# A change to a kernel

A Trainium2 kernel in raw Bass. Each change is traced through the code before it is run; then its result is given, and at the end why.

## The inputs

From the reference program:

~~~python
D_MODEL = 1024
BATCH = 1
SEQ = 512
DEPTH = 1
HEAD_DIM = 64
D_MIX = D_MODEL
D_CONV = D_MIX // 2
D_ATTN = D_MIX - D_CONV
N_HEADS = D_ATTN // HEAD_DIM
CONV_WIDTH = 3
DILATED_BRANCHES = ((128, 1), (512, 4), (2048, 16))
BLOCK = 128
D_FF = ((-(-8 * D_MODEL // 3) + 255) // 256) * 256
D_IN = 3 * D_CONV + 3 * D_ATTN
EPS = 1e-6
SSM_WIDTH = D_MODEL // 2
SSM_GROUP = 16
SSM_GROUPS = SSM_WIDTH // SSM_GROUP
SSM_STATE = 64
SSM_CHUNK_MAX = 512
DT_MIN = 1e-3
DT_MAX = 1e-1
ATTN_HEADS = 8
ATTN_WIDTH = ATTN_HEADS * HEAD_DIM
IDX_HEADS = 8
IDX_DIM = 64
IDX_SCALE = (IDX_HEADS * IDX_DIM) ** -0.5
TOPK_MAX = 256
Q_BLOCK = 128
RMS_EPS = 1e-6
IN_WIDTHS = (
    SSM_WIDTH,
    SSM_WIDTH,
    ATTN_WIDTH,
    HEAD_DIM,
    HEAD_DIM,
    ATTN_WIDTH,
    IDX_HEADS * IDX_DIM,
    IDX_DIM,
    IDX_HEADS,
    D_MODEL,
    D_MODEL,
)
IN_COLS = sum(IN_WIDTHS)
IN_SPLITS = tuple(int(s) for s in np.cumsum(IN_WIDTHS)[:-1])
_drawn_inputs = setup_inputs
def setup_inputs(seed=0):
    out = dict(first_inputs(seed))
    for name, value in second_inputs(seed + 1).items():
        if name != "x":
            out[name + "_2"] = value
    return out
def setup_inputs(seed=0):
    import zlib
    import numpy as np
    out = dict(_drawn_inputs(seed))
    spreads = {}
    factors = {'norm_g_2': 8.0,
     'b_mod_2': 8.0,
     'a_re_2': 64.0,
     'a_im_2': 64.0,
     'b_re_2': 64.0,
     'b_im_2': 64.0,
     'c_re_2': 64.0,
     'c_im_2': 64.0,
     'log_dt_2': 64.0,
     'b_glu_2': 57.596}
    for name, (base, spread) in spreads.items():
        noise = np.random.default_rng([zlib.crc32(name.encode()), seed]).standard_normal(out[name].shape)
        drawn = base * np.exp(spread * noise) if base else spread * noise
        out[name] = __import__('jax').numpy.asarray(drawn.astype(out[name].dtype))
    for name, factor in factors.items():
        out[name] = (out[name] * factor).astype(out[name].dtype)
    return out
~~~

## The kernel

This version passes the check below. Parts that the changes do not touch are left out, as marked.

~~~python
import concourse.bass as bass
from concourse import mybir
from contextlib import ExitStack
import numpy as np
F32 = mybir.dt.float32
F32R = mybir.dt.float32r
I32 = mybir.dt.int32
ALU = mybir.AluOpType
ACT = mybir.ActivationFunctionType
AX = mybir.AxisListType
P = 128
S = 512
TB = S // P
D = 1024
KD = D // P
HALF = D // 2
KH = HALF // P
HD = 64
NPAIR = 4
# ... lines 20 to 26 left out
IDX_SCALE = float((8 * 64) ** -0.5)
G2, NST, GP = 32, 64, 16
NCH = G2 * NST // P
# ... lines 30 to 40 left out
N_IX = N_KV + 2
N_S5 = N_IX + 2 * NPAIR
# ... lines 43 to 47 left out
OFF = [0, 512, 896, 1152, 1280]
V_GMIX, V_CONV, V_GCONV, V_GATT, V_GFFN, V_C, V_NG, V_BMOD, V_BGLU, V_DSK, V_FG, V_GQ, V_GK = \
    0, 8, 20, 24, 28, 36, 44, 52, 76, 84, 88, 96, 97
NV1 = 98
W_ARE, W_AIM, W_LDT = 0, 16, 32
NV2 = 48
C_ID, C_DG, C_BD, C_M1, C_END = 0, 128, 256, 384, 896
# ... lines 55 to 65 left out
class Steps:
    def __init__(self, eng, sem):
        self.eng, self.sem, self.base, self.k, self.i, self.per = eng, sem, 0, 0, None, 0
    def mark(self, ins):
        ins.then_inc(self.sem, 1)
        self.k += 1
        return self.k
    def need(self, k=None):
        k = self.k if k is None else k
        self.eng.wait_ge(self.sem, self.base + k if self.i is None else self.i * self.per + (self.base + k))
# ... lines 76 to 80 left out
def program(nc, io):
    (x, g_mix, w_in, conv_w, g_q, g_k, g_conv_out, g_attn_out, w_out, g_ffn, w_gate, w_up, w_down,
     c_2, norm_g_2, w_mod_2, b_mod_2, w_in_2, a_re_2, a_im_2, b_re_2, b_im_2, c_re_2, c_im_2,
     d_skip_2, log_dt_2, w_glu_2, b_glu_2, w_a_o_2, w_b_o_2, w_out_2, final_g_2, consts) = io[:-1]
    out = io[-1]
    e_dram = nc.dram_tensor("rotations", [NCH, P, 2, S], F32, kind="Internal").ap()
    with ExitStack() as ctx:
        base = (nc.sbuf_base + 63) // 64 * 64
        top = [base]
        def at(name, shape, dt=F32, off=None):
            size = 4 * int(np.prod(shape[1:]))
            if off is None:
                off = top[0]
                top[0] += (size + 31) // 32 * 32
            return nc.alloc_sbuf_tensor_at(name, shape, dt, offset=off)
        def sem(name):
            return ctx.enter_context(nc.semaphore(name))
        PB = [ctx.enter_context(nc.psum_tensor(f"bank{b}", [P, S], F32)) for b in range(8)]
        SB, TBANK, OB = (PB[4], PB[5]), (PB[6], PB[2]), PB[7]
        xT = at("xT", [P, KD, S])
        hH, hL = at("hH", [P, KD, S], F32R), at("hL", [P, KD, S], F32R)
# ... lines 102 to 104 left out
        cst = at("cst", [P, C_M1])
        vec, svec = at("vec", [P, NV1]), at("svec", [P, NV2])
        ones = at("ones", [P, P])
        epst = at("epst", [P, 1])
        csil, mod, gs = at("csil", [P, KD]), at("mod", [P, 3 * KD]), at("gs", [P, KD])
        mx, nmx, rs, rinv = (at(n, [P, 8]) for n in ("mx", "nmx", "rs", "rinv"))
        sm = at("sm", [P, 24])
        sp = at("sp", [P, 20, NCH])
        spi = at("spi", [P, NCH], I32)
        hbg, ldt = at("hbg", [P, KH]), at("ldt", [P, 2])
        m8 = at("m8", [P, 3, 8])
# ... lines 116 to 122 stand in the diff
            at(n, [P, S], F32, A0 + 2048 * j) for j, n in enumerate(names))
        cuP = at("cuP", [P, S + 2], F32, A0 + 2048 * 13)
        mixH, mixL = at("mixH", [P, KD, S], F32R, A0 + 32768), at("mixL", [P, KD, S], F32R, A0 + 49152)
        macc = at("macc", [P, 3 * D], F32, A0 + 65536)
        mraw = [at(f"mraw{s}", [P, D], F32, A0 + 77824 + 4096 * s) for s in range(2)]
        ssc, ssa = at("ssc", [P, S], F32, A0 + 86016), at("ssa", [P, S], F32, A0 + 88064)
        rc, ra = at("rc", [P, S], F32, A0), at("ra", [P, S], F32, A0 + 2048)
        nt1, nt2 = at("nt1", [P, S], F32, A0 + 4096), at("nt2", [P, S], F32, A0 + 6144)
        wo1, wo2 = at("wo1", [P, S], F32, A0 + 8192), at("wo2", [P, S], F32, A0 + 10240)
# ... lines 132 to 152 left out
        r1, gt, ut, sg, a32, sqx = (at(n, [P, S], F32, B0 + 26624 + 2048 * j) for j, n in
# ... lines 154 to 164 left out
        kvraw, kiraw = at("kvraw", [P, S], F32, B0), at("kiraw", [P, S], F32, B0 + 2048)
        xaS = at("xaS", [P, S], F32, B0 + 20480)
        mask1 = at("mask1", [P, S], F32, B0 + 40960)
        pw = at("pw", [P, 2, LEVELS, NCH], F32, B0 + 43008)
# ... lines 169 to 176 stand in the diff
        gfree = [sem(f"gfree{s}") for s in range(2)]
# ... lines 178 to 186 stand in the diff
        tr_mm, t_free, pv, o_free, yo_rdy = (sem(n) for n in ("tr_mm", "t_free", "pv", "o_free", "yo_rdy"))
        ssum, ssm, rr, nt_done = (sem(n) for n in ("ssum", "ssm", "rr", "nt_done"))
        x1_rdy, x1h, x1l = sem("x1_rdy"), sem("x1h"), sem("x1l")
        sg_rdy, a32_rdy, ah_rdy, a_done, dn_done = (sem(n) for n in ("sg_rdy", "a32_rdy", "ah_rdy", "a_done", "dn_done"))
        mod_mm, pw_rdy, e_out = sem("mod_mm"), sem("pw_rdy"), sem("e_out")
        sq2_rdy, sq2_used, h2f, h2h, h2_done = (sem(n) for n in ("sq2_rdy", "sq2_used", "h2f", "h2h", "h2_done"))
        trig_a, trig_r = sem("trig_a"), sem("trig_r")
        kdup, bd_rdy, s5_tr, s5_ev, bb_rdy, rot_rdy = (
            sem(n) for n in ("kdup", "bd_rdy", "s5_tr", "s5_ev", "bb_rdy", "rot_rdy"))
        kv_tr, kv_ev, ix_ready, relu_rdy, r_used = (sem(n) for n in ("kv_tr", "kv_ev", "ix_ready", "relu_rdy", "r_used"))
        xa_rdy, bu_done, bu_free, h_rdy, y_mm, y_free, yg_rdy, ya_h, ya_done = (
            sem(n) for n in ("xa_rdy", "bu_done", "bu_free", "h_rdy", "y_mm", "y_free", "yg_rdy", "ya_h", "ya_done"))
        e_full = [sem(f"e_full{s}") for s in range(2)]
        e_used = sem("e_used")
        th_rdy, y2h, y2_done, ybh, yb_done = (
            sem(n) for n in ("th_rdy", "y2h", "y2_done", "ybh", "yb_done"))
        mg_rdy, mgh, mg_done = sem("mg_rdy"), sem("mgh"), sem("mg_done")
        x3_rdy, xf_rdy, xf_tr, ot_done, fin = (sem(n) for n in ("x3_rdy", "xf_rdy", "xf_tr", "ot_done", "fin"))
        def wait(eng, s, v):
            if not (isinstance(v, int) and v <= 0):
                eng.wait_ge(s, v)
        class Slot:
            def __init__(self, first, j=0, per=0, i=0):
                c = first + j
                self.par = c % 2
                self.n = c + per * i if isinstance(i, int) else i * per + c
                self.half = c // 2 + per // 2 * i if isinstance(i, int) else i * (per // 2) + c // 2
                self.gf = self.half - (KF // 2 if c >= N_KV else 0)
            def next(self, k=2):
                s = Slot(0)
                s.par, s.n, s.half, s.gf = self.par, self.n + k, self.half + k // 2, self.gf + k // 2
                return s
# ... lines 219 to 221 left out
            eng.wait_ge(gfree[s.par], s.gf + 1)
        def blk(t, k):
            return t[:, k * P:(k + 1) * P]
# ... lines 225 to 232 stand in the diff
                wait(sp_, lo_done, s.n - 1)
                dst = raw[s.par][:].rearrange("p (k c) -> p k c", k=shape)[:, :, 0:width]
                sp_.dma_start(dst, src).then_inc(w_full[s.par], 16)
# ... lines 236 to 273 left out
            def at_(i, last):
                s = Slot(N_AT + 1, 0, 2, i)
                wait(sp_, lo_done, s.n - 1)
                for e in range(2):
                    dst = raw[s.par][:].rearrange("p (k e c) -> p k e c", k=KH, e=2)[:, :, e, :]
                    src = w_glu_2[0].rearrange("(k p) c -> p k c", p=P)[:, :, bass.ds(i * P + e * HALF, P)]
                    sp_.dma_start(dst, src).then_inc(glu_full if e else w_full[s.par], 16)
# ... lines 281 to 285 left out
            with sp_.Fori(0, KD // 2) as i:
                load(Slot(N_AB, 0, 2, i), cols(w_a_o_2, i * (2 * P), 2 * P), 2 * P, KH)
                load(Slot(N_AB, 1, 2, i), cols(w_b_o_2, i * (2 * P), 2 * P), 2 * P, KH)
            with sp_.Fori(0, KD // 2) as i:
                for s in range(2):
                    load(Slot(N_O2, s, 2, i), cols(w_out_2, i * (2 * P) + s * P))
            for t in range(TB):
                sp_.wait_ge(fin, t + 1)
                sp_.dma_start(out[0, t * P:(t + 1) * P, :], out_tok[:, t, :]).then_inc(out_done, 16)
            sp_.wait_ge(out_done, 16 * TB)
# ... lines 296 to 317 stand in the diff
                    pool.dma_start(mraw[m % 2][:], w_mod_2[0][bass.ds(i * (2 * P) + (m // 3) * P, P),
                                                             (m % 3) * D:(m % 3 + 1) * D]).then_inc(m_full[m % 2], 16)
            pool.wait_ge(pw_rdy, 1)
            pool.wait_ge(pv, 2 * NPAIR)
            st = Steps(pool, pstep)
            with pool.Fori(0, NCH // 2) as i:
# ... lines 324 to 347 left out
            for e, (b, c) in enumerate(((b_re_2, c_re_2), (b_im_2, c_im_2))):
                pool.dma_start(braw[:, e], b[0].rearrange("(s g) n p -> (g n) s p", g=2)).then_inc(s5_in, 16)
                pool.dma_start(craw[:, e], c[0].rearrange("(k g) p n -> (g p) k n", g=8)).then_inc(s5_in, 16)
            pool.wait_ge(s5_ev, 2)
            pool.wait_ge(s5_cv, 1)
# ... lines 353 to 359 left out
            def rotations(c, i):
                pool.wait_ge(e_used, i * 4 + (c + 1))
                src = e_dram[bass.ds(i * 4 + c, 1)] if not isinstance(i, int) else e_dram[i * 4 + c:i * 4 + c + 1]
                pool.dma_start(ebuf[c % 2][:], src.rearrange("a p e t -> (a p) e t")).then_inc(e_full[c % 2], 16)
# ... lines 364 to 388 left out
        def _(pe):
            mm = nc.tensor.matmul
            def transposes(dst, srcs, idn=ident):
                for t, src in enumerate(srcs):
                    m, kk = src.shape[1], src.shape[0]
                    ins = nc.tensor.transpose(dst[0:m, t * P:t * P + kk], src, idn[0:kk, 0:kk])
                return ins
            def products(s, terms):
                pe.wait_ge(lo_done, s.n + 1)
                for k, rh, rl, o, a, z in terms:
                    mm(o, blk(wH[s.par], k), rh, start=a, stop=False)
                    mm(o, blk(wH[s.par], k), rl, start=False, stop=False)
                    ins = mm(o, blk(wL[s.par], k), rh, start=False, stop=z)
                ins.then_inc(slot_used, 1)
            def project(s, m=P, each=None):
                wait(pe, gfree[s.par], s.gf)
                pe.wait_ge(lo_done, s.n + 1)
                o = PB[s.par][0:m, :]
                for k in range(KD):
                    a, b = wH[s.par][:, k * P:k * P + m], wL[s.par][:, k * P:k * P + m]
                    if each is not None:
                        pe.wait_ge(each, k + 1)
                    mm(o, a, hH[:, k, :], start=(k == 0), stop=False)
                    mm(o, a, hL[:, k, :], start=False, stop=False)
                    ins = mm(o, b, hH[:, k, :], start=False, stop=(k == KD - 1))
                ins.then_inc(slot_used, 1)
# ... lines 415 to 424 left out
            def attend(a, v, vcol):
# ... lines 426 to 431 left out
                wait(pe, o_free, a + 1)
                for hh in range(2):
                    r = slice(HD * hh, HD * hh + HD)
                    pe.wait_ge(t_free, a * 8 + (4 * hh + 4 + 2))
                    for kb in range(TB):
                        ins = mm(OB[r, P * kb:S], v[:, kb, vcol(hh)], pT[:, hh, OFF[kb]:OFF[kb + 1]],
                                 start=(kb == 0), stop=(kb == TB - 1), skip_group_check=True)
                    ins.then_inc(pv, 1)
# ... lines 440 to 459 stand in the diff
                for e, sq in enumerate((sqq, sqk)):
                    mm(SB[e][:], bdones, sq[:], start=True, stop=True).then_inc(ss_mm, 1)
            def mix(i, last):
                for j in range(3):
                    project(Slot(3, j, 6, i))
                freed(pe, Slot(2, 0, 6, i))
                transposes(PB[3], [vT[:, blkc(b)] for b in range(TB)]).then_inc(vtr, 1)
# ... lines 467 to 469 left out
                if not last:
                    qkv(6, i)
                pe.wait_ge(vt_done, i + 1)
# ... lines 473 to 479 stand in the diff
                mix(i, False)
            mix(NPAIR - 1, True)
            pe.wait_ge(ssum, 1)
            mm(PB[4][:], ones[:], ssc[:], start=True, stop=True).then_inc(ssm, 1)
            pe.wait_ge(ssum, 2)
            mm(PB[5][:], ones[:], ssa[:], start=True, stop=True).then_inc(ssm, 1)
            for c in range(3 * KD):
                ins = mm(PB[6][:, c:c + 1], macc[:, blkc(c)], ones[:, 0:1], start=True, stop=True)
            ins.then_inc(mod_mm, 1)
# ... lines 489 to 496 left out
            mm(PB[4][:], ones[:], ss1[:], start=True, stop=True).then_inc(ssm, 1)
# ... lines 498 to 501 left out
            def down(i, first, last):
                for s in range(2):
# ... lines 504 to 510 left out
                    for d in (range(KD) if not first or s else (2, 3, 4, 5, 6, 7, 0, 1)):
# ... lines 512 to 516 left out
                        ins = mm(PB[d][:], blk(wL[s], d), rh, start=False, stop=z, skip_group_check=True)
                        if z and d < KD - 1:
                            ins.then_inc(dn_done, 1)
                    ins.then_inc(slot_used, 1)
# ... lines 521 to 524 left out
            for d in range(KD):
                pe.wait_ge(sq2_rdy, d + 1)
                mm(PB[0][:], ones[:], (sqx, a32)[d % 2][:], start=(d == 0), stop=(d == KD - 1),
                   skip_group_check=True).then_inc(sq2_used, 1)
# ... lines 529 to 557 left out
            def y_out(j, c):
# ... lines 559 to 562 left out
                for e, h in enumerate(((hr0, hr1)[c % 2], (hi0, hi1)[c % 2])):
                    ins = mm(OB[:], cpS[:, c, e, :], h[:], start=False, stop=(c == 3 and e == 1), skip_group_check=True)
                ins.then_inc(y_mm, 1)
            def s5(j, last):
                pe.wait_ge(bb_rdy, j + 1)
                pe.wait_ge(xa_rdy, j + 1)
                for c in range(4):
                    pe.wait_ge(bu_free, j * 4 + (c + 1))
                    r = slice(32 * c, 32 * c + 32)
                    for e in range(2):
                        ins = mm((SB if c % 2 == 0 else TBANK)[e][:], bbS[r, e, :], xaS[r, :], start=True, stop=True)
# ... lines 574 to 604 left out
            pe.wait_ge(y2_done, KH)
            pe.wait_ge(yb_done, KH)
# ... lines 607 to 612 left out
            def to_tokens(i):
                for s in range(2):
                    pe.wait_ge(xf_rdy, i * 2 + (s + 1))
                    wait(pe, ot_done, i * 2 + 1)
                    transposes(TBANK[s], [(t3, t4)[s][:, blkc(b)] for b in range(TB)]).then_inc(xf_tr, 1)
# ... lines 618 to 625 left out
            for t in range(TB):
                ins = mm(PB[4][:, t:t + 1], gr[:, blkc(t)], ones[:, 0:1], start=True, stop=True)
            ins.then_inc(ssm, 1)
        @block.scalar
        def _(act):
            A = nc.scalar.activation
            def copy(o, i_, scale=1.0):
                return A(o, i_, ACT.Copy, scale=scale)
            def split_hi(s):
                act.wait_ge(w_full[s.par], s.half * 16 + 16)
                wait(act, slot_used, s.n - 1)
                copy(wH[s.par][:], raw[s.par][:]).then_inc(hi_done, 1)
            def used(s):
                act.wait_ge(slot_used, s.n + 1)
            def rsqrt(o, ps, scale, k, done):
                act.wait_ge(ssm, k)
                A(o, ps, ACT.Ln, bias=epst[:, 0:1], scale=scale).then_inc(astep, 1)
                a_n[0] += 1
                act.wait_ge(astep, a_n[0])
                A(o, o, ACT.Exp, scale=-0.5).then_inc(done, 1)
            a_n = [0]
# ... lines 647 to 669 stand in the diff
            def qkv(first, i, a):
                s = [Slot(first, j, 6, i) for j in range(3)]
                wait(act, qn_rdy, a)
                wait(act, ss_mm, a * 2)
                for sl, dst, sq in ((s[0], qraw, sqq), (s[1], kraw, sqk)):
                    used(sl)
                    copy(dst[:], PB[sl.par][:])
                    A(sq[:], PB[sl.par][:], ACT.Square).then_inc(gfree[sl.par], 1)
                    split_hi(sl.next())
                used(s[2])
                wait(act, vtr, a)
                copy(vT[:], PB[s[2].par][:]).then_inc(gfree[s[2].par], 1)
            def head_rsqrt(a):
                for e, r in enumerate((rq, rk)):
                    act.wait_ge(ss_mm, a * 2 + (e + 1))
                    A(r[:], SB[e][:], ACT.Ln, bias=epst[:, 0:1], scale=1.0 / HD).then_inc(ss_rd, 1)
                    act.wait_ge(ss_rd, a * 2 + (e + 1))
                    A(r[:], r[:], ACT.Exp, scale=-0.5).then_inc(rs_rdy, 1)
            def softmax(a):
                for hh in range(2):
                    act.wait_ge(nm, a * 2 + (hh + 1))
                    for b in range(TB):
                        c = 4 * hh + b
                        l = L[:, hh, CB[b]:CB[b + 1]]
                        ins = A(l, l, ACT.Exp, bias=nmx[:, c:c + 1], accum_out=rs[:, c:c + 1])
                    ins.then_inc(ex, 1)
            def p_evac(a):
                for hh in range(2):
                    for kb in range(TB):
                        act.wait_ge(tr_mm, a * 8 + (4 * hh + kb + 1))
                        n = S - P * kb
                        copy(pT[:, hh, OFF[kb]:OFF[kb + 1]], TBANK[kb % 2][:, 0:n]).then_inc(t_free, 1)
            def mix(i, last):
# ... lines 703 to 705 left out
                if not (isinstance(i, int) and i == 0):
                    wait(act, ych, i + 1)
                copy(u_s[:], PB[u.par][:]).then_inc(gfree[u.par], 1)
# ... lines 709 to 715 left out
                A(dyn(mixH, i), yc[:], ACT.Identity, scale=vec[:, bass.ds(i + V_GCONV, 1)]).then_inc(ych, 1)
# ... lines 717 to 791 left out
            with act.Fori(0, NPAIR) as i:
# ... lines 793 to 798 left out
                for hh in range(2):
                    for b in range(1, TB):
# ... lines 801 to 803 left out
                        A(relu_b[u % 2][:, 0:P * (b + 1)], SB[u % 2][:, 0:P * (b + 1)], ACT.Relu,
                          scale=IDX_SCALE).then_inc(relu_rdy, 1)
# ... lines 806 to 866 left out
            with act.Fori(0, KD // 2) as i:
# ... lines 868 to 871 left out
                for e in range(2):
                    act.wait_ge(mg_rdy, i * 2 + (e + 1))
                    copy(dyn(hH, i * 2 + e), dyn(tga, i * 2 + e), 0.5).then_inc(mgh, 1)
            def out2(i, last):
                for s in range(2):
# ... lines 877 to 883 left out
                    A((t3, t4)[s][:], dyn(xT, d), ACT.Identity, scale=vec[:, bass.ds(d + V_FG, 1)]).then_inc(xf_rdy, 1)
# ... lines 885 to 888 left out
            A(sm[:, 12:16], PB[4][:, 0:4], ACT.Ln, bias=epst[:, 0:1], scale=1.0 / D).then_inc(astep, 1)
            a_n[0] += 1
            act.wait_ge(astep, a_n[0])
            A(sm[:, 16:20], sm[:, 12:16], ACT.Exp, scale=-0.5).then_inc(rr, 1)
        @block.vector
        def _(dve):
            v = nc.vector
            TT, TS, STT = v.tensor_tensor, v.tensor_scalar, v.scalar_tensor_tensor
            MU, AD, SU = ALU.mult, ALU.add, ALU.subtract
# ... lines 898 to 903 left out
            def split_lo(s):
                dve.wait_ge(hi_done, s.n + 1)
                TT(wL[s.par][:], raw[s.par][:], wH[s.par][:].bitcast(F32), SU).then_inc(lo_done, 1)
            def used(s):
                dve.wait_ge(slot_used, s.n + 1)
            def newton(r, ss, scale, ta, tb):
                mark(TS(ta, ss, scale, EPS, MU, AD))
                mark(TT(tb, r, r, MU))
                need()
                mark(TT(tb, tb, ta, MU))
                need()
                mark(TS(tb, tb, -0.5, 1.5, MU, AD))
                need()
                return mark(TT(r, r, tb, MU))
            for s, n in ((sc_free, 2), (m_used, 3), (r_used, 3), (bu_free, 2), (e_used, 2), (h_rdy, 1), (ot_done, 1), (ya_done, 1)):
                for _ in range(n):
# ... lines 920 to 955 stand in the diff
                for f in fs:
                    need()
                    mark(f())
            MAGIC, PI, TWO_PI = 12582912.0, 3.1415925, 6.283185307179586
            LN2H, LN2L = 0.693359375, -2.12194440e-4
            def exp(dst, src):
                z, n, r, p = par(8), par(9), par(10), par(11)
                seq(lambda: TS(z, src, -87.0, 88.0, ALU.max, ALU.min),
                    lambda: TS(n, z, 1.4426950408889634, MAGIC, MU, AD),
                    lambda: TS(n, n, MAGIC, None, SU),
                    lambda: STT(r, n, -LN2H, z, MU, AD),
                    lambda: STT(r, n, -LN2L, r, MU, AD),
                    lambda: TS(p, r, 1 / 5040, None, MU))
                for c in (1 / 720, 1 / 120, 1 / 24, 1 / 6, 1 / 2, 1.0):
                    seq(lambda: STT(p, p, c, r, AD, MU))
                seq(lambda: TS(n, n, 127.0, None, AD),
                    lambda: v.tensor_copy(spi[:], n),
                    lambda: TS(spi[:], spi[:], 23, None, ALU.logical_shift_left),
# ... lines 974 to 979 stand in the diff
            C3 = TWO_PI - C1 - C2
            th, n, r, t = par(2), par(9), par(4), par(10)
            seq(lambda: TT(th, aim, par(0), MU),
                lambda: TS(n, th, 1 / TWO_PI, MAGIC, MU, AD),
                lambda: TS(n, n, MAGIC, None, SU),
                lambda: STT(th, n, -C1, th, MU, AD),
                lambda: STT(th, n, -C2, th, MU, AD),
                lambda: STT(th, n, -C3, th, MU, AD),
                lambda: TS(r, th, PI, -PI, ALU.min, ALU.max),
                lambda: TS(par(5), th, TWO_PI / 4, None, AD),
                lambda: TS(t, par(5), PI, -TWO_PI, ALU.is_gt, MU),
                lambda: TT(par(5), par(5), t, AD),
# ... lines 992 to 997 stand in the diff
            seq(lambda: TT(nr, par(1), cs, MU),
                lambda: TS(nr, nr, -1.0, None, AD),
                lambda: TT(ni, par(1), sn, MU),
# ... lines 1001 to 1006 left out
                lambda: TT(crr, crr, t, AD),
                lambda: TT(crr, crr, rd, MU),
                lambda: TT(cri, ni, are, MU),
# ... lines 1010 to 1015 stand in the diff
                c, s = pw[:, 0, k, :], pw[:, 1, k, :]
                need()
                mark(TT(par(9), c, s, SU))
                mark(TT(par(10), c, s, AD))
                need()
                mark(STT(pw[:, 1, k + 1, :], c, 2.0, s, MU, MU))
# ... lines 1022 to 1024 left out
            def qk_norm(a):
# ... lines 1026 to 1028 left out
                STT(kn[:], kraw[:], vec[:, V_GK:V_GK + 1], rk[:], MU, MU).then_inc(qn_rdy, 1)
            def score_max(a, masks):
                for hh in range(2):
# ... lines 1032 to 1038 left out
                    TS(nmx[:, 4 * hh:4 * hh + 4], mx[:, 4 * hh:4 * hh + 4], -1.0, None, MU).then_inc(nm, 1)
            def normalise(a):
                for hh in range(2):
# ... lines 1042 to 1044 left out
                    for b in range(TB):
                        l = L[:, hh, CB[b]:CB[b + 1]]
                        ins = TS(l, l, rinv[:, 4 * hh + b:4 * hh + b + 1], None, MU)
                    ins.then_inc(pn, 1)
            def mod_rows(i, ms):
                for m in ms:
                    dve.wait_ge(m_full[m % 2], i * 48 + 16 * (m // 2 + 1))
                    wait(dve, m_used, i * 6 + m + 1)
                    o = macc[:, (m % 3) * D:(m % 3 + 1) * D]
                    STT(o, mraw[m % 2][:], col(csil, i * 2 + m // 3), o, MU, AD).then_inc(m_used, 1)
            def mix(i, last):
# ... lines 1056 to 1062 left out
                TS(cv[:], cuP[:, 2:S + 2], col(vec, i + (V_CONV + 8)), None, MU).then_inc(gfree[gc.par], 1)
# ... lines 1064 to 1070 left out
                wait(dve, ych, i + 1)
# ... lines 1072 to 1079 left out
                if not last:
                    split_lo(Slot(3, 3, 6, i).next())
                    mod_rows(i, range(2, 4))
                    split_lo(Slot(3, 4, 6, i).next())
                    mod_rows(i, range(4, 6))
                    split_lo(Slot(3, 5, 6, i).next())
                else:
                    mod_rows(i, range(2, 6))
# ... lines 1088 to 1096 stand in the diff
                mix(i, False)
                st.leave(NPAIR - 1)
            mix(NPAIR - 1, True)
            need()
            v.memset(ss1[:], 0.0).then_inc(ssum, 1)
            v.memset(nt1[:], 0.0).then_inc(ssum, 1)
            dve.wait_ge(mod_mm, 1)
# ... lines 1104 to 1112 stand in the diff
                for s in range(2):
                    sl, d = Slot(N_WO, s, 2, i), i * 2 + s
                    used(sl)
                    mark(TT(wo1[:], PB[s][:], rc[:], MU))
                    TT(wo2[:], PB[2 + s][:], ra[:], MU).then_inc(gfree[s], 1)
                    need()
                    mark(TT(dyn(xT, d), dyn(xT, d), wo1[:], AD))
                    freed(dve, sl)
                    need()
                    TT(dyn(xT, d), dyn(xT, d), wo2[:], AD).then_inc(x1_rdy, 1)
                    split_lo(sl.next())
                    dve.wait_ge(x1h, d + 1)
                    mark(TT(ss1[:], ss1[:], sqx[:], AD))
                    STT(dyn(hL, d), dyn(xT, d), col(vec, d + V_GFFN), dyn(hH, d).bitcast(F32), MU, SU).then_inc(x1l, 1)
                    need()
                    mark(v.memset(m8[:, 0, 0:1], 0.0))
# ... lines 1129 to 1135 stand in the diff
                g_, u_ = Slot(N_FF, 0, 2, i), Slot(N_FF, 1, 2, i)
                used(g_)
                TT(gt[:], PB[0][:], r1[:], MU).then_inc(gfree[0], 1)
                split_lo(g_.next())
                used(u_)
                TT(ut[:], PB[1][:], r1[:], MU).then_inc(gfree[1], 1)
                split_lo(u_.next())
                dve.wait_ge(sg_rdy, i + 1)
                freed(dve, u_)
                TT(a32[:], sg[:], ut[:], MU).then_inc(a32_rdy, 1)
                dve.wait_ge(ah_rdy, i + 1)
                TT(dyn(aL, i), a32[:], dyn(aH, i).bitcast(F32), SU).then_inc(a_done, 1)
                mark(v.memset(m8[:, 0, 0:1], 0.0))
                st.leave(KF)
            with dve.Fori(0, KF // 2) as i:
                for s in range(2):
                    split_lo(Slot(N_DN, s, 2, i).next())
            for d in range(KD):
                if d < KD - 1:
                    dve.wait_ge(dn_done, d + 1)
                else:
                    dve.wait_ge(slot_used, N_DN + KF)
# ... lines 1158 to 1164 stand in the diff
                STT(hL[:, d, :], (sg, a32)[d % 2][:], mod[:, d:d + 1], hH[:, d, :].bitcast(F32), AD, SU
                    ).then_inc(h2_done, 1)
            for d in range(KD):
                wait(dve, h2_done, d - 1)
                STT((sg, a32)[d % 2][:], xT[:, d, :], gs[:, d:d + 1], r1[:], MU, MU).then_inc(h2f, 1)
# ... lines 1170 to 1172 left out
            dve.wait_ge(s5_in, 64)
            dve.wait_ge(e_out, 16 * NCH)
# ... lines 1175 to 1182 left out
            for g2 in range(2):
                r = slice(HD * g2, HD * g2 + HD)
                mark(TT(bdg[r, 0, :, GP * g2:GP * g2 + GP], tb_[0][r], tb_[1][r], SU))
                ins = TT(bdg[r, 1, :, GP * g2:GP * g2 + GP], tb_[2][r], tb_[3][r], AD)
            ins.then_inc(bd_rdy, 1)
            for k, (raw_, dst) in enumerate(((kvraw, kn), (kiraw, k2))):
                freed(dve, Slot(N_KV, k))
                v.tensor_copy(dst[0:HD, :], raw_[0:HD, :])
                v.tensor_copy(dst[HD:P, :], raw_[0:HD, :]).then_inc(kdup, 1)
                split_lo(Slot(N_KV, k).next())
            for e in range(2):
                dve.wait_ge(s5_tr, 3 + e)
                for g2 in range(2):
                    src = PB[4 + e][0:HD, :].rearrange("n (s g q) -> n s g q", g=2, q=GP)[:, :, g2, :]
                    ins = TS(cTt[HD * g2:HD * g2 + HD, e, :, GP * g2:GP * g2 + GP], src, (1.0, -1.0)[e], None, MU)
            ins.then_inc(s5_cv, 1)
# ... lines 1199 to 1201 left out
            with dve.Fori(0, NPAIR) as i:
                q, z = Slot(N_IX, 0, 2, i), Slot(N_IX, 1, 2, i)
                split_lo(q.next())
                for hh in range(2):
                    for b in range(1, TB):
                        u = 3 * hh + b - 1
                        dve.wait_ge(relu_rdy, i * 6 + (u + 1 + 2))
                        wait(dve, r_used, i * 6 + u + 1)
# ... lines 1210 to 1223 left out
            def take8(m):
                need(m)
                settled(dve)
                for b in range(3):
                    w = work[:, CB[b + 1]:CB[b + 2]]
                    mark(v.match_replace(w, m8[:, b, :], w, GONE))
            def gelu_low(j):
                dve.wait_ge(ya_h, j + 1)
# ... lines 1232 to 1238 stand in the diff
                    dve.wait_ge(bu_done, q + 1)
                    dve.wait_ge(e_full[c % 2], j * 32 + 16 * (c // 2 + 1))
                    dve.wait_ge(h_rdy, q + 1)
# ... lines 1242 to 1256 left out
                    need(a)
                    TT(t1[:], gr[:], co, MU)
                    need()
# ... lines 1260 to 1268 stand in the diff
            with dve.Fori(1, KH - 1) as j:
                st.enter(j - 1, S5_STEPS)
                s5(j, False)
                st.leave(KH - 2)
            s5(KH - 1, True)
            gelu_low(KH - 1)
# ... lines 1275 to 1283 left out
            def att(i, last):
# ... lines 1285 to 1291 left out
                STT(dyn(sza, i), thg[:], 1.0, dyn(sza, i), AD, MU).then_inc(gfree[1], 1)
                dve.wait_ge(y2h, i + 1)
                STT(dyn(y2L, i), dyn(sza, i), 0.5, dyn(y2H, i).bitcast(F32), MU, SU).then_inc(y2_done, 1)
# ... lines 1295 to 1301 left out
                STT(dyn(ybL, i), dyn(szb, i), 1.0, dyn(ybH, i).bitcast(F32), MU, SU).then_inc(yb_done, 1)
# ... lines 1303 to 1307 left out
            with dve.Fori(0, KD // 2) as i:
                st.enter(i, 3)
                for s, tg in enumerate((tga, tgb)):
# ... lines 1311 to 1313 left out
                    STT(dyn(tg, i * 2 + 1), dyn(tg, i * 2 + 1), 1.0, PB[s + 2][:], AD, MU).then_inc(gfree[s], 1)
# ... lines 1315 to 1320 left out
                for e in range(2):
                    d = i * 2 + e
                    dve.wait_ge(mgh, d + 1)
                    STT(dyn(hL, d), dyn(tga, d), 0.5, dyn(hH, d).bitcast(F32), MU, SU).then_inc(mg_done, 1)
# ... lines 1325 to 1328 left out
            def residual(i, j, last=False):
                sl, d, s = Slot(N_O2, j, 2, i), i * 2 + j, j % 2
                used(sl)
                STT(dyn(xT, d), PB[s][:], col(mod, d + 2 * KD), dyn(xT, d), MU, AD).then_inc(x3_rdy, 1)
# ... lines 1333 to 1352 left out
                st.leave(KD // 2 - 2)
            residual(KD // 2 - 1, 0, True)
            tokens(KD // 2 - 2)
# ... lines 1356 to 1362 stand in the diff
                TS(out_tok[:, t, :], out_tok[:, t, :], sm[:, 16 + t:17 + t], None, MU).then_inc(fin, 1)
_INS = ["x", "g_mix", "w_in", "conv_w", "g_q", "g_k", "g_conv_out", "g_attn_out", "w_out", "g_ffn", "w_gate", "w_up",
        "w_down", "c_2", "norm_g_2", "w_mod_2", "b_mod_2", "w_in_2", "a_re_2", "a_im_2", "b_re_2", "b_im_2", "c_re_2",
        "c_im_2", "d_skip_2", "log_dt_2", "w_glu_2", "b_glu_2", "w_a_o_2", "w_b_o_2", "w_out_2", "final_g_2"]
# ... lines 1367 to 1379 left out
~~~

## The check

Each version is built for the chip and then run in the instruction-level simulator with its race detector on. The run must end, and the outputs must be finite and agree with the reference within bounds. A version can fail by a data race, a semaphore race, a deadlock, NaN or inf, wrong values, a read of memory that it has not written, or a refusal by the build. The simulator fills memory that was never written with NaN and refuses most reads of bytes that still belong to an earlier tile. The race detector takes semaphore waits and drains, with what follows from them, as order. Queue order serves between TensorE's matmuls and transposes, except in the row-tile case below; on another engine it does not order a compute instruction's write after an earlier compute instruction's read, whatever the distance. It also counts as data races, when nothing orders them, two engines on one PSUM bank and 32-partition quadrant, reads included; two matmuls from different row tiles of one tiling mode into one bank and quadrant; and two Pool instructions in which different Q7 cores both read or both write the same 16 partitions, the cores being counted from each operand's start partition. A wait on an engine's compute instruction covers its earlier compute instructions. Most reads of SBUF or PSUM bytes last written under another tensor's name are refused, padding included.

## Change 1, to the kernel above

~~~diff
--- before.py
+++ after.py
@@ -116,7 +116,7 @@
         ident, diag, bdones = cst[:, C_ID:C_DG], cst[:, C_DG:C_BD], cst[:, C_BD:C_M1]
         A0 = top[0]
         aH, aL = at("aH", [P, KF, S], F32R, A0), at("aL", [P, KF, S], F32R, A0 + 4 * KF * S)
-        x_tok, xn_tok = at("x_tok", [P, TB, D], F32, A0), at("xn_tok", [P, TB, D], F32, A0 + 16384)
+        x_tok = at("x_tok", [P, TB, D], F32, A0)
         row1, row2 = at("row1", [P, P], F32, A0 + 32768), at("row2", [P, P], F32, A0 + 33280)
         names = ["qraw", "kraw", "vT", "u_s", "sqq", "sqk", "rq", "rk", "cv", "yc", "sqc", "yo", "sqa"]
         (qraw, kraw, vT, u_s, sqq, sqk, rq, rk, cv, yc, sqc, yo, sqa) = (
@@ -169,8 +169,9 @@
         vt2 = at("vt2", [P, TB, HD], F32, B0 + 43008)
         wtok = at("wtok", [P, TB, 8], F32, B0 + 44032)
         assert B0 + 44160 <= nc.sbuf_usable_end
-        x_in, cst_in, mask_in, glu_full, vec_in, s5_in, out_done = (
-            sem(n) for n in ("x_in", "cst_in", "mask_in", "glu_full", "vec_in", "s5_in", "out_done"))
+        x_in = [sem(f"x_in{t}") for t in range(TB)]
+        cst_in, mask_in, glu_full, vec_in, vecp_in, svec_in, s5_in, out_done = (
+            sem(n) for n in ("cst_in", "mask_in", "glu_full", "vec_in", "vecp_in", "svec_in", "s5_in", "out_done"))
         w_full = [sem(f"w_full{s}") for s in range(2)]
         hi_done, lo_done = sem("hi_done"), sem("lo_done")
         slot_used = sem("slot_used")
@@ -178,9 +179,10 @@
         m_full = [sem(f"m_full{s}") for s in range(2)]
         m_used = sem("m_used")
         vstep, astep, pstep = sem("vstep"), sem("astep"), sem("pstep")
-        pe_pre, pre_done, init_v, init_a = (sem(n) for n in ("pe_pre", "pre_done", "init_v", "init_a"))
-        ss0, r0d, xn_done, hin_done, vec_rdy, s5_cv = (
-            sem(n) for n in ("ss0", "r0d", "xn_done", "hin_done", "vec_rdy", "s5_cv"))
+        pe_pre, vec_cp, init_v, init_p = (sem(n) for n in ("pe_pre", "vec_cp", "init_v", "init_p"))
+        r0d, xt_mm, xt_done, sq0_rdy, sq0_used, h1f, h1h, h1_done, vec_rdy, s5_cv = (
+            sem(n) for n in ("r0d", "xt_mm", "xt_done", "sq0_rdy", "sq0_used", "h1f", "h1h", "h1_done", "vec_rdy",
+                             "s5_cv"))
         ss_mm, ss_rd, rs_rdy, qn_rdy = (sem(n) for n in ("ss_mm", "ss_rd", "rs_rdy", "qn_rdy"))
         vtr, vt_done, ych = sem("vtr"), sem("vt_done"), sem("ych")
         sc_ready, sc_free, nm, ex, pn = (sem(n) for n in ("sc_ready", "sc_free", "nm", "ex", "pn"))
@@ -225,8 +227,9 @@
         block = ctx.enter_context(nc.Block())
         @block.sync
         def _(sp_):
+            sp_.dma_start(cst[:], consts[:, 0:C_M1]).then_inc(cst_in, 16)
             for t in range(TB):
-                sp_.dma_start(x_tok[:, t, :], x[0, t * P:(t + 1) * P, :]).then_inc(x_in, 16)
+                sp_.dma_start(x_tok[:, t, :], x[0, t * P:(t + 1) * P, :]).then_inc(x_in[t], 16)
             def cols(w, c, n=P):
                 return w[0].rearrange("(k p) c -> p k c", p=P)[:, :, bass.ds(c, n)]
             def load(s, src, width=P, shape=KD):
@@ -296,22 +299,16 @@
         @block.gpsimd
         def _(pool):
             g = nc.gpsimd
-            pool.dma_start(cst[:], consts[:, 0:C_M1]).then_inc(cst_in, 16)
-            pool.dma_start(mask1[:], consts[:, C_M1:C_END]).then_inc(mask_in, 16)
-            rows = [(g_mix, V_GMIX, 8), (g_conv_out, V_GCONV, 4), (g_attn_out, V_GATT, 4), (g_ffn, V_GFFN, 8),
-                    (c_2, V_C, 8), (norm_g_2, V_NG, 8), (b_mod_2, V_BMOD, 24), (b_glu_2, V_BGLU, 8),
-                    (d_skip_2, V_DSK, 4)]
-            for v, r, n in rows:
-                pool.dma_start(row1[r:r + n, :], v.rearrange("a (n p) -> (a n) p", p=P)).then_inc(vec_in, 16)
             pool.dma_start(row1[V_CONV:V_CONV + 12, :],
-                           conv_w.rearrange("a w (n p) -> (a w n) p", p=P)).then_inc(vec_in, 16)
-            pool.dma_start(row1[V_FG:V_FG + 8, :], final_g_2.rearrange("(n p) -> n p", p=P)).then_inc(vec_in, 16)
+                           conv_w.rearrange("a w (n p) -> (a w n) p", p=P)).then_inc(vecp_in, 16)
+            pool.dma_start(row1[V_FG:V_FG + 8, :], final_g_2.rearrange("(n p) -> n p", p=P)).then_inc(vecp_in, 16)
             for r, v in ((V_GQ, g_q), (V_GK, g_k)):
                 for e in range(2):
-                    pool.dma_start(row1[r:r + 1, e * HD:(e + 1) * HD], v).then_inc(vec_in, 16)
-            for r, v in ((W_ARE, a_re_2), (W_AIM, a_im_2)):
-                pool.dma_start(row2[r:r + NCH, :], v[0].rearrange("(s g) n -> s (g n)", g=2)).then_inc(vec_in, 16)
-            pool.dma_start(ldt[W_LDT:W_LDT + NCH, :], log_dt_2[0].rearrange("(s g) -> s g", g=2)).then_inc(vec_in, 16)
+                    pool.dma_start(row1[r:r + 1, e * HD:(e + 1) * HD], v).then_inc(vecp_in, 16)
+            pool.dma_start(mask1[:], consts[:, C_M1:C_END]).then_inc(mask_in, 16)
+            g.memset(macc[:], 0.0)
+            g.memset(ssc[:], 0.0)
+            g.memset(ssa[:], 0.0).then_inc(init_p, 1)
             with pool.Fori(0, NPAIR) as i:
                 for m in range(6):
                     pool.wait_ge(m_used, i * 6 + (m + 2))
@@ -440,20 +437,27 @@
             for s in (y_mm, y_mm, ix_ready, xf_tr):
                 pe.nop().then_inc(s, 1)
             pe.wait_ge(cst_in, 16)
-            pe.wait_ge(vec_in, 16 * 18)
+            pe.wait_ge(svec_in, 16 * 3)
             pe.wait_ge(r0d, 1)
-            nc.tensor.transpose(PB[6][:, 0:NV1], row1[0:NV1, :], ident[0:NV1, 0:NV1]).then_inc(pe_pre, 1)
             nc.tensor.transpose(PB[7][:, 0:NV2], row2[0:NV2, :], ident[0:NV2, 0:NV2]).then_inc(pe_pre, 1)
-            for f in range(2 * KD):
-                src = xn_tok if f < KD else x_tok
-                if f == 0:
-                    pe.wait_ge(xn_done, 1)
-                wait(pe, pre_done, f - 1)
-                transposes(PB[f % 2], [src[:, t, (f % KD) * P:(f % KD) * P + P] for t in range(TB)]).then_inc(pe_pre, 1)
-            pe.wait_ge(pre_done, 2 * KD)
-            def qkv(first, i):
+            for t in range(TB):
+                pe.wait_ge(x_in[t], 16)
+                for k in range(KD):
+                    if t == 0 and k == 6:
+                        pe.wait_ge(vec_in, 16 * 9)
+                        pe.wait_ge(vecp_in, 16 * 6)
+                        nc.tensor.transpose(PB[6][:, 0:NV1], row1[0:NV1, :], ident[0:NV1, 0:NV1]).then_inc(pe_pre, 1)
+                        pe.wait_ge(vec_cp, 2)
+                    ins = transposes(PB[k][:, t * P:(t + 1) * P], [x_tok[:, t, k * P:(k + 1) * P]])
+                    if t == TB - 1:
+                        ins.then_inc(xt_mm, 1)
+            for k in range(KD):
+                pe.wait_ge(sq0_rdy, k + 1)
+                mm(PB[0][:], ones[:], (sqx, a32)[k % 2][:], start=(k == 0), stop=(k == KD - 1),
+                   skip_group_check=True).then_inc(sq0_used, 1)
+            def qkv(first, i, each=None):
                 for j in range(3):
-                    project(Slot(first, j, 6, i))
+                    project(Slot(first, j, 6, i), each=None if j else each)
             def head_sums(a, ks):
                 freed(pe, ks)
                 pe.wait_ge(sc_free, a * 8 + 2)
@@ -473,7 +477,7 @@
                 attend(i, vtok, lambda hh: slice(HD * hh, HD * hh + HD))
                 if not last:
                     head_sums(i + 1, Slot(7, 0, 6, i))
-            qkv(0, 0)
+            qkv(0, 0, h1_done)
             freed(pe, Slot(0, 2))
             head_sums(0, Slot(1))
             with pe.Fori(0, NPAIR - 1) as i:
@@ -647,23 +651,30 @@
             def load_set(n):
                 nc.scalar.add_instruction(mybir.InstLoadActFuncSet(
                     name=nc.get_next_instruction_name(), act_func_set_id=n, ins=[], outs=[]))
+            for r, v in ((W_ARE, a_re_2), (W_AIM, a_im_2)):
+                act.dma_start(row2[r:r + NCH, :], v[0].rearrange("(s g) n -> s (g n)", g=2)).then_inc(svec_in, 16)
+            act.dma_start(ldt[W_LDT:W_LDT + NCH, :], log_dt_2[0].rearrange("(s g) -> s g", g=2)).then_inc(svec_in, 16)
+            for v, r, n in [(g_mix, V_GMIX, 8), (g_conv_out, V_GCONV, 4), (g_attn_out, V_GATT, 4), (g_ffn, V_GFFN, 8),
+                            (c_2, V_C, 8), (norm_g_2, V_NG, 8), (b_mod_2, V_BMOD, 24), (b_glu_2, V_BGLU, 8),
+                            (d_skip_2, V_DSK, 4)]:
+                act.dma_start(row1[r:r + n, :], v.rearrange("a (n p) -> (a n) p", p=P)).then_inc(vec_in, 16)
+            load_set(6)
+            for k in range(KD):
+                act.wait_ge(xt_done, k + 1)
+                wait(act, sq0_used, k - 1)
+                A((sqx, a32)[k % 2][:], xT[:, k, :], ACT.Square).then_inc(sq0_rdy, 1)
+            split_hi(Slot(0))
             act.wait_ge(init_v, 1)
-            act.wait_ge(x_in, 16 * TB)
-            for t in range(TB):
-                ins = A(xn_tok[:, t, :], x_tok[:, t, :], ACT.Square, accum_out=sm[:, t:t + 1])
-            ins.then_inc(astep, 1)
+            act.wait_ge(sq0_used, KD)
+            A(r1[:], PB[0][:], ACT.Ln, bias=epst[:, 0:1], scale=1.0 / D).then_inc(astep, 1)
             a_n[0] += 1
             act.wait_ge(astep, a_n[0])
-            A(sm[:, 4:8], sm[:, 0:4], ACT.Ln, bias=epst[:, 0:1], scale=1.0 / D).then_inc(astep, 1)
-            a_n[0] += 1
-            act.wait_ge(astep, a_n[0])
-            A(sm[:, 8:12], sm[:, 4:8], ACT.Exp, scale=-0.5).then_inc(ss0, 1)
-            split_hi(Slot(0))
+            A(r1[:], r1[:], ACT.Exp, scale=-0.5).then_inc(rr, 1)
             split_hi(Slot(1))
+            for k in range(KD):
+                act.wait_ge(h1f, k + 1)
+                copy(hH[:, k, :], (sg, a32)[k % 2][:]).then_inc(h1h, 1)
             act.wait_ge(vec_rdy, 1)
-            for k in range(KD):
-                act.wait_ge(pe_pre, 2 + k + 1)
-                A(hH[:, k, :], PB[k % 2][:], ACT.Identity, scale=vec[:, V_GMIX + k:V_GMIX + k + 1]).then_inc(hin_done, 1)
             A(csil[:], vec[:, V_C:V_C + KD], ACT.Silu).then_inc(trig_a, 1)
             act.wait_ge(trig_r, 1)
             A(sp[:, 6:8, :], sp[:, 4:6, :], ACT.Sin).then_inc(trig_a, 1)
@@ -920,36 +931,14 @@
                     dve.nop().then_inc(s, 1)
             v.memset(epst[:], EPS).then_inc(init_v, 1)
             v.memset(ones[:], 1.0)
-            v.memset(macc[:], 0.0)
-            v.memset(ssc[:], 0.0)
-            m_init = mark(v.memset(ssa[:], 0.0))
-            dve.wait_ge(vec_in, 16 * 18)
+            mark(v.memset(cuP[:, 0:2], 0.0))
+            dve.wait_ge(svec_in, 16 * 3)
             for e in range(2):
                 ins = v.tensor_copy(row2[32:48, e * HD:(e + 1) * HD], ldt[32:48, e:e + 1].broadcast_to([NCH, HD]))
             ins.then_inc(r0d, 1)
-            dve.wait_ge(ss0, 1)
-            need(newton(sm[:, 8:12], sm[:, 0:4], 1.0 / D, sm[:, 12:16], sm[:, 16:20]))
-            for t in range(TB):
-                ins = TS(xn_tok[:, t, :], x_tok[:, t, :], sm[:, 8 + t:9 + t], None, MU)
-            ins.then_inc(xn_done, 1)
-            dve.wait_ge(pe_pre, 2)
-            v.tensor_copy(vec[:], PB[6][:, 0:NV1])
-            ins = v.tensor_copy(svec[:], PB[7][:, 0:NV2])
-            mark(ins)
-            need()
-            mark(TS(hbg[:], vec[:, V_BGLU + KH:V_BGLU + 2 * KH], 0.5, None, MU))
-            TS(vec[:, V_GQ:V_GQ + 1], vec[:, V_GQ:V_GQ + 1], HD ** -0.5, None, MU).then_inc(vec_rdy, 1)
-            split_lo(Slot(0))
-            for k in range(KD):
-                dve.wait_ge(pe_pre, 2 + k + 1)
-                dve.wait_ge(hin_done, k + 1)
-                STT(hL[:, k, :], PB[k % 2][:], vec[:, V_GMIX + k:V_GMIX + k + 1], hH[:, k, :].bitcast(F32),
-                    MU, SU).then_inc(pre_done, 1)
-            for k in range(KD):
-                dve.wait_ge(pe_pre, 2 + KD + k + 1)
-                v.tensor_copy(xT[:, k, :], PB[k % 2][:]).then_inc(pre_done, 1)
-            split_lo(Slot(1))
-            mark(v.memset(cuP[:, 0:2], 0.0))
+            dve.wait_ge(pe_pre, 1)
+            v.tensor_copy(svec[:], PB[7][:, 0:NV2]).then_inc(vec_cp, 1)
+            dve.wait_ge(vec_cp, 1)
             def par(k):
                 return sp[:, k, :]
             def seq(*fs):
@@ -974,6 +963,8 @@
                     lambda: STT(dst, p, 1.0, spi[:].bitcast(F32), AD, MU))
             are, aim = svec[:, 0:NCH], svec[:, NCH:2 * NCH]
             exp(par(0), svec[:, 2 * NCH:3 * NCH])
+            dve.wait_ge(pe_pre, 2)
+            v.tensor_copy(vec[:], PB[6][:, 0:NV1]).then_inc(vec_cp, 1)
             seq(lambda: TT(par(12), are, par(0), MU))
             exp(par(1), par(12))
             C1, C2 = 6.28125, 1.93500518798828125e-3
@@ -992,6 +983,24 @@
                 lambda: TS(par(5), par(5), PI, -PI, ALU.min, ALU.max))
             need()
             v.tensor_copy(par(3), par(5)).then_inc(trig_r, 1)
+            mark(TS(hbg[:], vec[:, V_BGLU + KH:V_BGLU + 2 * KH], 0.5, None, MU))
+            TS(vec[:, V_GQ:V_GQ + 1], vec[:, V_GQ:V_GQ + 1], HD ** -0.5, None, MU).then_inc(vec_rdy, 1)
+            for k in range(KD):
+                dve.wait_ge(xt_mm, k + 1)
+                v.tensor_copy(xT[:, k, :], PB[k][:]).then_inc(xt_done, 1)
+            split_lo(Slot(0))
+            dve.wait_ge(rr, 1)
+            need(newton(r1[:], PB[0][:], 1.0 / D, gt[:], ut[:]))
+            def h1_low(k):
+                dve.wait_ge(h1h, k + 1)
+                TT(hL[:, k, :], (sg, a32)[k % 2][:], hH[:, k, :].bitcast(F32), SU).then_inc(h1_done, 1)
+            for k in range(KD):
+                wait(dve, h1_done, k - 1)
+                STT((sg, a32)[k % 2][:], xT[:, k, :], vec[:, V_GMIX + k:V_GMIX + k + 1], r1[:], MU, MU).then_inc(h1f, 1)
+                if k:
+                    h1_low(k - 1)
+            h1_low(KD - 1)
+            split_lo(Slot(1))
             dve.wait_ge(trig_a, 2)
             sn, cs = par(6), par(7)
             nr, ni, den, rd, crr, cri = (par(k) for k in (12, 13, 14, 8, 15, 16))
@@ -1010,6 +1019,7 @@
                 lambda: TT(t, nr, aim, MU),
                 lambda: TT(cri, cri, t, SU),
                 lambda: TT(cri, cri, rd, MU))
+            split_lo(Slot(0).next())
             mark(v.tensor_copy(pw[:, 0, 0, :], cs))
             mark(v.tensor_copy(pw[:, 1, 0, :], sn))
             for k in range(LEVELS - 1):
@@ -1088,9 +1098,8 @@
                 dve.wait_ge(o_free, i + 2)
                 mark(TT(ssa[:], ssa[:], sqa[:], AD))
                 mark(STT(dyn(mixL, i + KH), yo[:], col(vec, i + V_GATT), dyn(mixH, i + KH).bitcast(F32), MU, SU))
-            need(m_init)
-            dve.wait_ge(trig_a, 1)
-            for j in range(3):
+            dve.wait_ge(init_p, 1)
+            for j in range(1, 3):
                 split_lo(Slot(0, j).next())
             with dve.Fori(0, NPAIR - 1) as i:
                 st.enter(i, MIX_STEPS)
@@ -1104,9 +1113,9 @@
             mark(TT(mod[:], PB[6][:, 0:3 * KD], vec[:, V_BMOD:V_BMOD + 3 * KD], AD))
             need()
             mark(STT(gs[:], mod[:, KD:2 * KD], 1.0, vec[:, V_NG:V_NG + KD], AD, MU))
-            dve.wait_ge(rr, 1)
+            dve.wait_ge(rr, 2)
             need(newton(rc[:], PB[4][:], 1.0 / HALF, nt1[:], nt2[:]))
-            dve.wait_ge(rr, 2)
+            dve.wait_ge(rr, 3)
             need(newton(ra[:], PB[5][:], 1.0 / HALF, nt1[:], nt2[:]))
             with dve.Fori(0, KD // 2) as i:
                 st.enter(i, 8)
@@ -1129,7 +1138,7 @@
                 st.leave(KD // 2)
             need()
             v.memset(m8[:, 0, 0:1], 0.0).then_inc(ssum, 1)
-            dve.wait_ge(rr, 3)
+            dve.wait_ge(rr, 4)
             need(newton(r1[:], PB[4][:], 1.0 / D, gt[:], ut[:]))
             with dve.Fori(0, KF) as i:
                 st.enter(i, 1)
@@ -1158,7 +1167,7 @@
                 TT(xT[:, d, :], xT[:, d, :], PB[d][:], AD).then_inc(x1_rdy, 1)
             v.memset(cTt[:], 0.0)
             mark(v.memset(bdg[:], 0.0))
-            dve.wait_ge(rr, 4)
+            dve.wait_ge(rr, 5)
             need(newton(r1[:], PB[0][:], 1.0 / D, gt[:], ut[:]))
             def h2_low(d):
                 dve.wait_ge(h2h, d + 1)
@@ -1232,7 +1241,6 @@
                 STT(dyn(yaL, j), yg[:], 1.0, dyn(yaH, j).bitcast(F32), MU, SU).then_inc(ya_done, 1)
             def s5(j, last):
                 for c in range(4):
-                    split_lo(Slot(N_S5 + 1, c, 6, j).next())
                     q = j * 4 + c
                     br, bi = (b[:] for b in (SB if c % 2 == 0 else TBANK))
                     co, si = ebuf[c % 2][:, 0, :], ebuf[c % 2][:, 1, :]
@@ -1260,9 +1268,10 @@
                     TT(t2[:], gi[:], si, MU)
                     TT(t3[:], gr[:], si, MU)
                     TT(t4[:], gi[:], co, MU).then_inc(e_used, 1)
+                    split_lo(Slot(N_S5 + 1, c, 6, j).next())
+                    take8(m)
                     if c == 3 and not last:
                         split_lo(Slot(N_S5 + 1, 4, 6, j).next())
-                    take8(m)
                 split_lo(Slot(N_S5 + 1, 4 if last else 5, 6, j).next())
             split_lo(Slot(N_S5).next())
             s5(0, False)
@@ -1356,7 +1365,7 @@
             residual(KD // 2 - 1, 1, True)
             tokens(KD // 2 - 1)
             v.memset(m8[:, 0, 0:1], 0.0).then_inc(ssum, 1)
-            dve.wait_ge(rr, 5)
+            dve.wait_ge(rr, 6)
             dve.wait_ge(ot_done, KD + 1)
             need(newton(sm[:, 16:20], PB[4][:, 0:4], 1.0 / D, sm[:, 12:16], sm[:, 8:12]))
             for t in range(TB):
~~~

### Trace

**Step 1. Diff, in order.**
- `xn_tok` goes; `x_tok` stays at A0.
- `x_in` becomes four semaphores; `vecp_in`, `svec_in`, `vec_cp`, `init_p`, `xt_*`, `sq0_*`, `h1*` are added; `init_a`, `ss0`, `xn_done`, `hin_done`, `pre_done` go.
- SP loads `cst` first.
- Pool keeps six row DMAs, then `mask1`, then memsets of `macc`, `ssc`, `ssa`.
- PE: row2 goes to PB[7], x to PB[0..7], row1 to PB[6] mid-way, the sum of squares to PB[0]; the first projection waits on `h1_done`.
- ACT: 12 DMAs, squares, one rsqrt into `r1`, copies into `hH`.
- DVE: new preamble; `cuP` memset early; vec copy inside the exp sequence; `h1_low`; Slot(0).next() split earlier.
- `rr` waits rise by one.
- S5: the `split_lo` call at each c moves after the t1..t4 products, the one at c == 3 behind `take8`.

**Step 2. Memory.** `x_tok` covers A0..A0+16384. `cuP` starts at A0+26624, which was inside `xn_tok` before and is now free, so its early memset touches nothing live. `macc` is A0+65536..77824, `ssc` and `ssa` A0+86016..90112, row1 and row2 A0+32768..33792: disjoint. `r1, gt, ut, sg, a32, sqx` fill B0+26624..38912; `mask1` is at B0+40960. The line defining B0 is left out.

**Step 3. Row DMAs.** ACT's list has 9 entries (`vec_in` 144); Pool gives 2 + 4 = 6 (`vecp_in` 96); `svec_in` gets 3 (48). The waits are `16 * 9`, `16 * 6`, `16 * 3`, each the full total, so partial DMA increments cannot meet them early. Rows 0-7, 8-19, 20-87, 88-95, 96, 97 cover all 98. DVE reads `ldt[32:48]` after `svec_in` 48, and PE reads row2 after `r0d`.

**Step 4. PE transposes.** Could PB[7] or PB[6] be overwritten before DVE reads it? Row2 fills PB[7][:, 0:48], `pe_pre` = 1; DVE copies to `svec`, `vec_cp` = 1. At t=0, k=0..5 PE writes banks 0-5. At k=6 it puts row1 into PB[6], `pe_pre` = 2, then `pe.wait_ge(vec_cp, 2)` holds it until both copies are complete. DVE's second copy needs only `pe_pre` 2 and exp(par(0)), neither depending on later PE work, so no cycle. Banks 6 and 7 are then free.

**Step 5. Completion of x.** For t=3 each k increments `xt_mm`; DVE copies PB[k] after `xt_mm >= k+1`. PE is meanwhile on bank k+1 or later. The wait covers t=0..2 too. A transpose clears bits, not the other columns' data, so four in one bank are sound.

**Step 6. Sum of squares.** The k=0 matmul restarts PB[0] while DVE may still be copying PB[1..7]: is PB[0] itself free? `sq0_rdy` 1 follows ACT's `xt_done >= 1`, which is the copy of PB[0]. The same chain covers the `ones` memset, issued earlier on DVE. `sqx` is rewritten at k=2 after `sq0_used >= 1`; `a32` at k=3 after 2; at k=7 after 6. ACT reads PB[0] after `sq0_used` 8, and `epst` after `init_v`. The Ln-to-Exp hand-over waits on `astep` 1.

**Step 7. Newton and h1.** DVE waits `rr` 1, then `newton(r1[:], PB[0][:], 1.0 / D, gt[:], ut[:])`: ACT's PSUM read is over, and PE's next PB[0] write waits for `h1_done` 1. Trips: k=0 writes `sg`; k=1 writes `a32`, then `h1_low(0)` waits `h1h` 1; k=2 waits `h1_done` 1 before rewriting `sg`, so both readers (ACT through `h1h`, DVE through `h1_done`) are finished. k=7 waits 6; `h1_low(7)` closes the row. The RAW of `sg` in `h1_low` is ordered through `h1f`, ACT, `h1h`. At k=0 `a32` and `sqx` had their last PE readers before `rr`.

**Step 8. DVE reading `vec`.** The vec copy carries `vec_cp`, which DVE does not wait on again. DRAIN alone does not make a same-engine read safe (the Trainium skill, VectorE). Later `seq` calls mark instructions issued after the copy and `need()` them; the `need()` before the `trig_r` copy covers it, hence also `hbg` and the V_GQ scaling. `svec` has the explicit wait on `vec_cp` 1.

**Step 9. Cycle among ACT, DVE and PE.** ACT order: squares, split_hi(0), Ln/Exp, split_hi(1), eight copies, `vec_rdy`, Silu, `trig_r`, Sin. DVE order: `trig_r`, `vec_rdy`, xT copies, split_lo(0), `rr`, h1, split_lo(1), `trig_a` 2. Each wait points to something earlier on the other side. Slot 2's `split_lo` needs `hi_done` 3: ACT's `qkv` needs `slot_used` 1, for which PE needs `lo_done` 1 and `h1_done` 8, both past. SP's load of slot 2 needs `lo_done` 1. The line calling ACT's first `qkv` is left out. The split order 0, 1, 2, 3, 4 is kept.

**Step 10. Removed waits.** `need(m_init)` protected `macc`, `ssc`, `ssa`; `dve.wait_ge(init_p, 1)` is on Pool's last memset and covers the others. `trig_a` 1 protected `csil`; `trig_a` 2 earlier is stronger. Overwriting `x_tok` with `qraw` follows `slot_used` 1, after all PE transposes. Attention buffers possibly over `sg` or `r1` are written after PE work that followed `h1_done` 8.

**Step 11. rr count.** New 1; rc 2, ra 3, r1 4, h2 5, final 6. The waits read 2, 3, 4, 5, 6. The final newton on `sm` writes its temporaries before reading them.

**Step 12. S5.** Could the delayed split starve PE? The split at c makes slot N_S5+3+c. SP's load of it needs `lo_done >= N_S5+2+c`, supplied at c-2. `bu_done` for c comes before any use of that slot as far as printed; PE and ACT lines inside are left out. The order c=3, 4, 5 is unchanged, and `split_lo` marks no step, so S5_STEPS holds. `take8` still does `need(m)`.

**Step 13. Build.** Counted semaphores come to about 114, below the 256 on the core, of which some are reserved. Pool's memsets are in SBUF; ACT may issue DMAs; the STT has one pointer scalar and two SBUF inputs starting at partition 0.

**Step 14. Weighing.** No printed line leaves a fault. The riskiest access is PE's reuse of PB[0] for the sum and then the projection, closed by `sq0_rdy` and `pe.wait_ge(each, k + 1)`. The remaining risk sits in the unprinted S5 and aliasing lines. The forecast is a pass.

Verdict before the run: it passes the check (chance of passing: 84 in 100).

### Result

The version failed with a data race.

~~~text
RaceCondition: Single-core race (core 0)
READ(mask1_166) without proper synchronization with prior op WRITE(mask1_166) that updates mask_in to 16, but this READ only waited on mask_in >= 0. The prior op is SDMA packets on SWDGE queue 0 (qPoolDynamic) engines 0,1,2,3,4,5,6,7,8,9,10,11,12,13,14,15 (#6 on engine 0).
Prior Instruction I-522 :  PL DMACopy out=[dt.float32@mask1_166_set:[[512, 128], [1, 512]]] in=[dt.float32@in_constants_dram_set+384:[[896, 128], [1, 512]]] queue=qPoolDynamic mode=Copy oob_is_err=True cce_op=AluOpType.bypass single_packet=False ant_dge_precooked=False  update:S[mask_in]+=16
Current Instruction I-4554 : DVE TENSOR_TENSOR_REDUCE_ADD_MAX out=[dt.float32@L_125_set:[[2560, 128], [1, 128]], dt.float32@mx_66_set:[[8, 128], [1, 1]]] in=[dt.float32@bank4_set:[[512, 128], [1, 128]], dt.float32@mask1_166_set+384:[[512, 128], [1, 128]], -300000000000000000000000000000000000000, 1] isa_opcode=174 verify=True op_name=TENSOR_TENSOR_REDUCE_ADD_MAX rd1_en=True subdim=0 shape=CustomDveShape.TTSS imm2=0.0 row=1 perf_max=0 stateful=False 
~~~

## Trying a fix

The message says a DVE reduce into `mx` reads `mask1` at column 384 while the Pool-queue DMA that fills it and raises `mask_in` to 16 is unordered with it: DVE waited on `mask_in >= 0`, so no printed or left-out DVE wait counts it. Before the change the mask DMA preceded the row DMAs on that queue, and DVE's `dve.wait_ge(vec_in, 16 * 18)` covered it, since completion increments land after earlier writes of each engine. The change issues `mask1` after the last `vecp_in` DMA, and DVE waits on `svec_in`, raised from ACT. `init_p` comes from a memset, which proves nothing about a DMA's arrival. A repair must supply a wait for 16 before `score_max`; beside `dve.wait_ge(init_p, 1)` it runs once, ahead of all attention work, and leaves the preamble free.

~~~diff
--- before.py
+++ after.py
@@ -1100,4 +1100,5 @@
                 mark(STT(dyn(mixL, i + KH), yo[:], col(vec, i + V_GATT), dyn(mixH, i + KH).bitcast(F32), MU, SU))
             dve.wait_ge(init_p, 1)
+            dve.wait_ge(mask_in, 16)
             for j in range(1, 3):
                 split_lo(Slot(0, j).next())
~~~

The wait counts the whole increment of the only printed `mask_in` DMA and stands before the first `mix`, so every later DVE mask read is ordered. Pool issues that DMA without waiting on DVE, so no cycle arises, and no step or slot count moves. The other moved loads have their own waits at their first consumers. What remains is a second fault behind the first, in the moved S5 splits or the left-out lines; a pass is more likely. Chance of passing: 85 in 100.

The patched version passed the check.

The run confirms that the added wait orders the `mask1` reads and that no other fault shows in the simulator; the patched version was not run on a chip. It cures the fault and keeps the change. The try's "ahead of all attention work" holds for DVE only: PE's `qkv(0, 0, h1_done)` does not wait for it. DVE's next two splits now wait for a mask they do not read. The try's "must supply a wait for 16" is too strict. Issuing `mask1` before the `vecp_in` DMAs, untested, would put it under the full 96 that PE waits for before it raises `pe_pre` to 2, which DVE waits for.

## Why change 1 failed

The rule is on the Trainium skill's DMA page: a transfer has landed only at its full 16, and on SWDGE all 16 engines post their +1 after their own earlier writes. That is why the full 288 on `vec_in` had protected the mask. The detector found no other order for this read, so a chip may read stale mask bytes; this was not run on a chip.

The trace in hindsight. Steps 2 and 3 stopped short, and step 14 drew the wrong conclusion. Step 2 gave `mask1` only an address. Step 3 counted `vecp_in` to 96 and stopped before the next line, `pool.dma_start(mask1[:], consts[:, C_M1:C_END]).then_inc(mask_in, 16)`. Step 10 listed lost waits such as `need(m_init)` but left out what `dve.wait_ge(vec_in, 16 * 18)` had covered beyond the rows. Step 14's "No printed line leaves a fault" passed over a DMA whose semaphore had no printed wait.

Comparing Pool's two issue orders would have shown it: the mask went from before the 18 waited DMAs to after the six waited ones.

The printed declarations give the 114 semaphores of step 13. The `rr` counts of step 11 and the slot number N_S5+3+c of step 12 hold.

To carry over. When a DMA is moved behind others on its queue, or a wait on later DMAs is removed or narrowed, list each transfer those full counts had covered and find the wait that orders each one's first reader now. A semaphore on a later memset of the issuing engine does not show that its DMA has landed.
